# A change to a kernel

A Trainium2 kernel in raw Bass. Each change is traced through the code before it is run; then its result is given, and at the end why.

## The inputs

From the reference program:

~~~python
D_MODEL = 1024
BATCH = 1
SEQ = 128
DEPTH = 2
DEC_BATCH = 1
DEC_SEQ = 512
PAST_LEN = 128
GRID_W = 64
HEAD_DIM = 64
N_HEADS_A = 8
N_KV_HEADS = 2
Q_PER_KV = N_HEADS_A // N_KV_HEADS
N_HEADS_R = 8
D_ATTN = N_HEADS_A * HEAD_DIM
D_KV = N_KV_HEADS * HEAD_DIM
D_RWKV = N_HEADS_R * HEAD_DIM
WINDOW = 128
BLOCK = 128
ROPE_BASE = 10000.0
DECAY_RANK = 64
ICLR_RANK = 64
GATE_RANK = 128
CONV_W = 3
DECAY_SCALE = 0.606531
GN_EPS = 64e-5
N_KEYS = 128
N_EXPERTS = N_KEYS * N_KEYS
PEER_HEADS = 8
PEER_TOPK = 16
D_QUERY = 256
HALF_Q = D_QUERY // 2
PEER_CHUNK = 128
N_MOD = 6
EPS = 1e-6
NEG_INF = -1e30
D_IN = D_ATTN + 2 * D_KV + 3 * D_RWKV + 2 * DECAY_RANK + 2 * ICLR_RANK + GATE_RANK
kernel_name = "hybrid_dit_swa_rwkv7_peer_step"
~~~

The reference program's inputs, by name, type and shape:

~~~text
x_prompt: float32 [1, 128, 1024]
x_sample: float32 [1, 512, 1024]
cache_k: float32 [1, 2, 128, 2, 64]
cache_v: float32 [1, 2, 128, 2, 64]
state_rwkv: float32 [1, 2, 2, 8, 64, 64]
c: float32 [1, 1024]
c_ctx: float32 [1024]
w_mod: float32 [2, 1024, 6144]
b_mod: float32 [2, 6144]
norm1: float32 [2, 1024]
norm2: float32 [2, 1024]
w_in: float32 [2, 1024, 2688]
q_norm: float32 [2, 64]
k_norm: float32 [2, 64]
sink: float32 [2, 8]
conv_rkv: float32 [2, 3, 1536]
w0: float32 [2, 2, 512]
w2: float32 [2, 2, 64, 512]
a0: float32 [2, 2, 512]
a2: float32 [2, 2, 64, 512]
g2: float32 [2, 128, 512]
k_k: float32 [2, 512]
k_a: float32 [2, 512]
r_k: float32 [2, 8, 64]
ln_x_g: float32 [2, 512]
ln_x_b: float32 [2, 512]
w_out: float32 [2, 1024, 1024]
w_query: float32 [2, 1024, 2048]
sub_keys: float32 [2, 2, 128, 128]
expert_u: float32 [2, 16384, 1024]
expert_v: float32 [2, 16384, 1024]
~~~

## The kernel

This version passes the check below. Parts that the changes do not touch are left out, as marked.

~~~python
from contextlib import ExitStack, contextmanager
import numpy as np
import concourse.bass as bass
from concourse import mybir
F32 = mybir.dt.float32
F32R = mybir.dt.float32r
BF16 = mybir.dt.bfloat16
U32 = mybir.dt.uint32
ALU = mybir.AluOpType
ACT = mybir.ActivationFunctionType
AX = mybir.AxisListType
P = 128
D = 1024
KB = D // P
CTX, LAT = 128, 512
T = CTX + LAT
TILES = T // P
HALF = T // 2
LAYERS = 2
HD = 64
HEADS = 8
D_R = 512
RB = D_R // P
IN_BLOCKS = 21
Q_BLOCKS = 16
OUT_BLOCKS = 8
W_BLOCKS = IN_BLOCKS + OUT_BLOCKS + Q_BLOCKS
Z_K, Z_V, Z_RKV, Z_WD, Z_AD, Z_GD = 4, 5, 6, 18, 19, 20
# ... lines 29 to 31 left out
GN_EPS = 64e-5
DECAY = 0.606531
CHUNK = 64
CHUNKS = T // CHUNK
# ... lines 36 to 38 left out
FIRST_SEM = 110
SEGMENTS = ((0, 0, CTX), (1, CTX, T))
# ... lines 41 to 49 left out
def stage(nc, *names):
    sems = [nc.alloc_semaphore(n, num=FIRST_SEM + i) for i, n in enumerate(names)]
    with nc.Block(name="stage_" + names[0], no_gpsimd_drain=True) as block:
        yield (block, *sems)
    nc.all_engine_barrier(sems_to_clear=range(FIRST_SEM, FIRST_SEM + len(sems)))
    for sem in sems:
        nc.release_semaphore(sem)
class Names:
    pass
class Chain:
    def __init__(self, eng, sem, base=0):
        self.eng, self.sem, self.base, self.n = eng, sem, base, 0
# ... lines 62 to 65 left out
    def mark(self, ins):
        self.n += 1
        ins.then_inc(self.sem, 1)
        return self.base + self.n
# ... lines 70 to 80 left out
            def _(sp):
                for dst, src in ((s.x, s.d["x_in"]), (cond, s.d["cond"]), (s.ones, s.d["ones"]), (s.blk, s.d["blk"]),
                                 (s.ident, s.d["ident"])):
                    sp.dma_start(dst[:], src).then_inc(loaded, 16)
                sp.wait_ge(loaded, 80)
            @block.scalar
            def _(act):
                act.wait_ge(loaded, 80)
                nc.scalar.activation(tanh_c[:], cond[:], ACT.Tanh, scale=0.5).then_inc(tanhed, 1)
            @block.vector
            def _(dve):
                link = Chain(dve, chain)
                dve.wait_ge(loaded, 80)
                dve.wait_ge(tanhed, 1)
                link(nc.vector.tensor_scalar(tanh_c[:], tanh_c[:], 0.5, 0.5, ALU.mult, ALU.add))
                link(nc.vector.tensor_tensor(cond[:], cond[:], tanh_c[:], ALU.mult))
                link(nc.vector.tensor_copy(s.silu_parts[:, :, 0:2], cond[:]))
                nc.vector.tensor_tensor(s.silu_parts[:, :, 2:4], cond[:], s.silu_parts[:, :, 0:2].bitcast(F32),
                                        ALU.subtract)
def modulation(nc, s, layer):
    CH = 4
    N = 48 // CH
    W = CH * P
    U = 3
    with ExitStack() as mem:
        w = mem.enter_context(nc.sbuf_tensor("mod_w", [P, U, KB, W], F32))
        w_hi = mem.enter_context(nc.sbuf_tensor("mod_w_hi", [P, U, KB, W], F32R))
        w_lo = mem.enter_context(nc.sbuf_tensor("mod_w_lo", [P, U, KB, W], F32R))
        rows = mem.enter_context(nc.sbuf_tensor("mod_rows", [4, U, W], F32))
        ps = mem.enter_context(nc.psum_tensor("mod_ps", [4, U, W], F32))
        ps_t = mem.enter_context(nc.psum_tensor("mod_ps_t", [P, 48 * 4], F32))
        with stage(nc, "mod_pv", *["mod_w%d" % u for u in range(U)], "mod_hi", "mod_split", "mod_done", "mod_rows", "mod_turned",
# ... lines 113 to 115 left out
            def _(sp):
                sp.dma_start(s.pv[:], s.d["pv"][bass.ds(layer, 1)].rearrange("a p n -> p (a n)")).then_inc(pv_loaded, 16)
                with sp.Fori(0, N // U) as i:
                    for u in range(U):
                        sp.wait_ge(split, i * U + u + 1)
                        sp.dma_start(w[:, u], s.d["w_mod"][bass.ds(layer * N + i * U + u, 1)]
                                     .rearrange("a p k n -> p (a k) n")).then_inc(w_loaded[u], 16)
            @block.scalar
            def _(act):
                act.sem_inc(rows_ready, U)
                def high(n, turn, u):
                    act.wait_ge(w_loaded[u], turn * 16 + 16)
                    act.wait_ge(done, n + 1)
                    nc.scalar.activation(w_hi[:, u], w[:, u], ACT.Copy).then_inc(hi_ready, 1)
# ... lines 130 to 143 left out
            def _(pe):
                pe.sem_inc(done, U)
                pe.sem_inc(turned, U)
                def product(n, u):
# ... lines 148 to 187 left out
def rms_modulate(nc, s, name, gain, shift, hi, lo):
    with ExitStack() as mem:
        sq = mem.enter_context(nc.sbuf_tensor(name + "_sq", [P, 2, T], F32))
        r = mem.enter_context(nc.sbuf_tensor(name + "_r", [P, T], F32))
        h = mem.enter_context(nc.sbuf_tensor(name + "_h", [P, 3, T], F32))
        ps = mem.enter_context(nc.psum_tensor(name + "_ps", [P, 2, 512], F32))
# ... lines 194 to 208 left out
            def _(pe):
                for kb in range(KB):
                    pe.wait_ge(sq_ready, kb + 1)
                    for q in range(2):
                        last = nc.tensor.matmul(ps[:, q, 0:HALF], s.ones[:], sq[:, kb % 2, q * HALF:(q + 1) * HALF],
                                                start=(kb == 0), stop=(kb == KB - 1))
                    last.then_inc(summed, 1)
# ... lines 216 to 239 left out
def matmul_split(nc, out, w_hi, w_lo, hi, lo, first, last):
    terms = ((w_hi, hi), (w_hi, lo), (w_lo, hi))
    for n, (a, b) in enumerate(terms):
        for q in range(2):
            ins = nc.tensor.matmul(out[:, q, 0:HALF], a, b[:, q * HALF:(q + 1) * HALF],
                                   start=(first and n == 0), stop=(last and n == 2))
    return ins
def project(nc, s, name, layer, first_block, n_blocks, unroll, hi, lo, evacuate, scores=None):
    U = unroll
    with ExitStack() as mem:
        raw = mem.enter_context(nc.sbuf_tensor(name + "_raw", [P, U, KB, P], F32))
        w_hi = mem.enter_context(nc.sbuf_tensor(name + "_whi", [P, U, KB, P], F32R))
        w_lo = mem.enter_context(nc.sbuf_tensor(name + "_wlo", [P, U, KB, P], F32R))
        ps = mem.enter_context(nc.psum_tensor(name + "_ps", [P, U, 2, 512], F32))
# ... lines 254 to 258 left out
            def _(sp):
                with sp.Fori(0, n_blocks // U) as i:
                    for u in range(U):
                        sp.wait_ge(split, i * U + u + 1)
                        sp.dma_start(raw[:, u], s.d["w_blocks"][bass.ds(layer * W_BLOCKS + first_block + i * U + u, 1)]
                                     .rearrange("a p k n -> p (a k) n")).then_inc(loaded[u], 16)
# ... lines 265 to 317 left out
def mixer_input(nc, s, layer, hi, lo, cum):
    order = [Z_AD, Z_WD] + [Z_RKV + 4 + b for b in range(4)] + [Z_RKV + 8 + b for b in range(4)] + \
            [Z_RKV + b for b in range(4)] + [Z_K, 0, 1, 2, 3, Z_V, Z_GD]
    N = len(order)
    FIRST = {name: order.index(n) for name, n in (("k", Z_RKV + 4), ("v", Z_RKV + 8), ("r", Z_RKV), ("qk", Z_K))}
    z, rk = s.z, s.rkv
# ... lines 324 to 330 left out
    def column(name, n):
        return s.pvs(name)[:, n:n + 1]
    def halves(ap):
        return ap.rearrange("p (q n) -> p q n", q=2)
    with ExitStack() as mem:
        def sb(name, shape, dt=F32):
            return mem.enter_context(nc.sbuf_tensor("mi_" + name, shape, dt))
        raw = sb("raw", [P, 2, KB, P])
        w_hi, w_lo = sb("w_hi", [P, 2, KB, P], F32R), sb("w_lo", [P, 2, KB, P], F32R)
# ... lines 340 to 343 left out
        squares = (z[:, Z_WD, :], z[:, Z_AD, :], spare[:, 0:T], spare[:, T:2 * T], z[:, Z_GD, :])
        sel = sb("sel", [P, 52])
        root_k, root_q = z[0:8, Z_GD, :], z[0:10, Z_WD, :]
        wide_k, wide_q = z[0:10, Z_V, :], z[0:10, Z_AD, :]
        ps = mem.enter_context(nc.psum_tensor("mi_ps", [P, 2, 2, 512], F32))
        side = mem.enter_context(nc.psum_tensor("mi_side", [P, 2, 2, 512], F32))
# ... lines 350 to 353 left out
        with stage(nc, *["mi_" + n for n in names]) as (block, *sems):
            e = dict(zip(names, sems))
            w_in = (e["w_in0"], e["w_in1"])
            @block.sync
            def _(sp):
                def load(n):
                    sp.dma_start(raw[:, n % 2], s.d["w_blocks"][bass.ds(layer * W_BLOCKS + order[n], 1)]
                                 .rearrange("a p k n -> p (a k) n")).then_inc(w_in[n % 2], 16)
# ... lines 362 to 377 left out
            def _(pool):
                chunks = running.rearrange("p (c t) -> p c t", c=CHUNKS)
                nc.gpsimd.memset(chunks[:, :, 1:], 1.0)
                nc.gpsimd.memset(chunks[:, :, 0:1], 0.0).then_inc(e["running"], 1)
                nc.gpsimd.memset(cum[:, 0:4, :, 0:1], 0.0).then_inc(e["running"], 1)
                nc.gpsimd.memset(cum[:, 4:8, :, CHUNK:], 0.0).then_inc(e["running"], 1)
                pool.wait_ge(e["v_turned"], TILES)
                pool.wait_ge(e["bonus"], 4)
                nc.gpsimd.memset(value, 0.0)
            @block.tensor
            def _(pe):
                mm, tr = nc.tensor.matmul, nc.tensor.transpose
                def project_block(n):
# ... lines 391 to 413 left out
                def summed(squares, b, n):
# ... lines 415 to 490 left out
            def _(act):
                def high(n):
                    act.wait_ge(w_in[n % 2], n // 2 * 16 + 16)
                    if n >= 2:
                        act.wait_ge(e["done"], n - 1)
                    nc.scalar.activation(w_hi[:, n % 2], raw[:, n % 2], ACT.Copy).then_inc(e["hi"], 1)
                def evacuate(n):
# ... lines 498 to 510 left out
                def rates_a(b):
# ... lines 512 to 515 left out
                    for d in range(2):
                        act.wait_ge(e["rate_tanh"], 2 * b + d + 1)
                        nc.scalar.activation(kmod[d][:, b, :], kmod[d][:, b, :], ACT.Copy, bias=0.5,
                                             scale=0.5).then_inc(e["rate_a"], 1)
# ... lines 520 to 534 left out
                for n in range(N):
# ... lines 536 to 545 left out
                    if 4 <= n < 8:
                        b = n - 4
                        act.wait_ge(e["conv"], b + 1)
                        nc.scalar.activation(z[:, 10 + b, :], rk[:, 4 + b, :], ACT.Square,
                                             scale=column("k_k", b)).then_inc(e["kk_sq"], 1)
# ... lines 551 to 557 left out
                    if n in (13, 14):
                        d = n - 13
                        act.wait_ge(e["kka"], 4 * d + 4)
                        for b in range(4):
                            nc.scalar.activation(kmod[d][:, b, :], kmod[d][:, b, :], ACT.Identity, bias=one_ka[:, b:b + 1],
                                                 scale=column("k_a", b)).then_inc(e["kmod"], 1)
# ... lines 564 to 572 left out
            def _(dve):
                v, link = nc.vector, Chain(dve, e["chain"])
                def low(n):
                    dve.wait_ge(e["hi"], n + 1)
                    v.tensor_tensor(w_lo[:, n % 2], raw[:, n % 2], w_hi[:, n % 2].bitcast(F32),
                                    ALU.subtract).then_inc(e["low"], 1)
# ... lines 579 to 587 left out
                v.tensor_scalar(half0[:, 8:16], s.pvs("w0"), 0.5, None, ALU.mult).then_inc(e["small"], 1)
                low(0)
                low(1)
                for n in range(N):
# ... lines 592 to 596 left out
                    if order[n] in conv_out:
                        dve.wait_ge(e["chain"], at)
                        shifted(order[n], 2).then_inc(e["conv"], 1)
                    if 8 <= n < 12:
                        b = n - 8
                        dve.wait_ge(e["rate_c"], 2 * b + 2)
                        for d in range(2):
                            flat = cum[:, 4 * d + b].rearrange("p c t -> p (c t)")
                            flat = flat if d == 0 else flat[:, ::-1]
                            v.tensor_tensor_scan(flat, running, flat, 0.0, ALU.mult,
                                                 ALU.add).then_inc(e["scanned"], 1)
                    if n == 9:
                        dve.wait_ge(e["kk_summed"], 1)
                        v.tensor_scalar(halves(root_k), side[0:8, 0, :, 0:HALF], EPS, None, ALU.add).then_inc(e["kk_ms"], 1)
                        dve.wait_ge(e["kk_sqrt"], 1)
                        v.reciprocal(root_k, root_k).then_inc(e["kk_root"], 1)
                    if n in (10, 11):
                        for b in (2 * (n - 10), 2 * (n - 10) + 1):
                            dve.wait_ge(e["kk_wide"], b + 1)
                            v.scalar_tensor_tensor(halves(kk[:, b, :]), halves(rk[:, 4 + b, :]), column("k_k", b),
                                                   side[:, 1 - b % 2, :, 0:HALF], ALU.mult, ALU.mult).then_inc(e["kk"], 1)
# ... lines 618 to 628 left out
                                                   ALU.mult, ALU.mult).then_inc(e["y"], 1)
                    if n in (14, 15):
                        d = n - 14
                        dve.wait_ge(e["kmod"], 4 * d + 4)
                        at = link.mark(v.tensor_tensor(kmod[d], kmod[d], rk[:, 4:8, :], ALU.mult))
                    if 15 <= n < 19:
                        b = n - 15
                        if b == 0:
                            dve.wait_ge(e["chain"], at)
                        dve.wait_ge(e["y_summed"], b + 1)
                        v.tensor_tensor(halves(rk[:, 4 + b, :]), side[:, 1 - b % 2, :, 0:HALF], halves(value[:, b, :]),
                                        ALU.mult).then_inc(e["bonus"], 1)
                    if n == 19:
                        dve.wait_ge(e["qk_summed"], 1)
                        v.tensor_scalar(halves(root_q), side[0:10, 0, :, 0:HALF], sel[0:10, 50:51], sel[0:10, 51:52], ALU.mult,
                                        ALU.add).then_inc(e["qk_ms"], 1)
                        dve.wait_ge(e["qk_sqrt"], 1)
                        v.reciprocal(root_q, root_q).then_inc(e["qk_root"], 1)
                for b in range(5):
                    dve.wait_ge(e["qk_wide"], b + 1)
# ... lines 649 to 700 stand in the diff
            return mem.enter_context(nc.sbuf_tensor("at_" + name, shape, F32))
        rope = sb("rope", [P, 2, LAT])
        swap = sb("swap", [P, P])
        rot = sb("rot", [P, 5, LAT])
        k_tiles = sb("k_tiles", [P, 7, P])
        v_tiles = sb("v_tiles", [P, 7, P])
        ck = sb("ck", [P, P])
        cv = sb("cv", [P, P])
        with mem.enter_context(ExitStack()) as inner:
            ps = inner.enter_context(nc.psum_tensor("rope_ps", [P, 5, LAT], F32))
            ps_v = inner.enter_context(nc.psum_tensor("rope_psv", [P, 2, 4 * P], F32))
            with stage(nc, "rope_loaded", "rope_kv_out", "rope_rotated", "rope_v_ready", "rope_cos",
                       "rope_chain", "rope_v_taken") as \
                    (block, loaded, kv_out, rotated, v_ready, cos_done, chain, v_taken):
                @block.sync
                def _(sp):
                    for dst, src in ((rope, s.d["rope"]), (swap, s.d["swap"]),
                                     (ck, s.d["cache_k"][bass.ds(layer, 1)].rearrange("a p n -> p (a n)")),
                                     (cv, s.d["cache_v"][bass.ds(layer, 1)].rearrange("a p n -> p (a n)"))):
                        sp.dma_start(dst[:], src).then_inc(loaded, 16)
                    sp.dma_start(s.d["kv_out"][bass.ds(layer, 1)].rearrange("a p b n -> p (a b) n"),
                                 s.z[:, Z_K:Z_V + 1, 0:CTX]).then_inc(kv_out, 16)
                    sp.wait_ge(kv_out, 16)
                @block.tensor
                def _(pe):
                    pe.wait_ge(loaded, 64)
# ... lines 727 to 734 left out
                def _(pool):
                    pool.wait_ge(loaded, 64)
                    pool.wait_ge(rotated, 1)
                    nc.gpsimd.tensor_tensor(s.z[:, 3:5, CTX:T], s.z[:, 3:5, CTX:T], bcast(rope[:, 0], 1, 2),
                                            ALU.mult).then_inc(cos_done, 1)
                @block.scalar
                def _(act):
                    act.wait_ge(v_ready, 1)
                    nc.scalar.activation(v_tiles[:, 0, :], ps_v[:, 0, 0:P], ACT.Copy).then_inc(v_taken, 1)
                    nc.scalar.activation(v_tiles[:, 2:5, :].rearrange("p a n -> p (a n)"), ps_v[:, 0, P:4 * P],
                                         ACT.Copy).then_inc(v_taken, 1)
                    nc.scalar.activation(v_tiles[:, 5, :], ps_v[:, 1, 0:P], ACT.Copy).then_inc(v_taken, 1)
# ... lines 747 to 775 left out
        with nc.Fori(0, TILES) as m:
            with stage(nc, "at_mask", "at_staged", "at_scores", "at_masked", "at_top", "at_exp",
# ... lines 778 to 781 left out
                def _(sp):
                    sp.dma_start(mask[:], s.d["masks"][bass.ds(m, 1)].rearrange("a p n -> p (a n)")).then_inc(mask_in, 16)
                def half(n):
                    return slice((n % 2) * HD, (n % 2) * HD + HD)
# ... lines 786 to 859 left out
def rwkv_stream(nc, s, w, d):
# ... lines 861 to 866 left out
    st.cum = w.cum[:, 4 * d:4 * d + 4]
    def channels(ap):
        return ap.rearrange("p (b t) -> p b t", t=P)
    def blocks(ap):
        return ap.rearrange("p (j t) -> p j t", t=CHUNK)
    home = w.home[d]
    W = home["W"].rearrange("p (n b t) -> p n b t", n=3, t=P)
# ... lines 874 to 885 left out
    st.ps = w.ps[:, 4 * d:4 * d + 4, :]
# ... lines 887 to 894 left out
def rwkv_scan(nc, s, w, layer):
# ... lines 896 to 901 left out
    with stage(nc, *["r%d_%s" % (d, n) for d in range(2) for n in names]) as (block, *sems):
# ... lines 903 to 918 left out
        def _(act):
# ... lines 920 to 928 left out
            def tokens(st, i, n, dst, bank, sign):
                act.wait_ge(st.e["tr_done"], 3 * i + n)
                nc.scalar.activation(dst.rearrange("p (h b) k -> p h b k", h=2),
                                     st.ps[:, bank, :].rearrange("p (b h k) -> p h b k", h=2, k=CHUNK), ACT.Copy,
                                     scale=sign).then_inc(st.e["tr_taken"], 1)
# ... lines 934 to 968 left out
        def _(pool):
# ... lines 970 to 979 left out
            def rk(st, i, n):
# ... lines 981 to 1096 left out
                        v.tensor_tensor(st.state[1 - n], st.ps[:, 1, 0:256], st.sum, ALU.add).then_inc(st.e["chain"], 1)
# ... lines 1098 to 1114 left out
        def _(pe):
            mm, tr = nc.tensor.matmul, nc.tensor.transpose
# ... lines 1117 to 1146 left out
            for i in range(TILES):
# ... lines 1148 to 1216 left out
                for n in range(2):
                    for st in streams:
# ... lines 1219 to 1227 left out
                        else:
                            pe.wait_ge(e["chain"], 1)
# ... lines 1230 to 1242 left out
def rwkv(nc, s, layer, cum):
    with ExitStack() as work:
        def wb(name, *shape):
            return work.enter_context(nc.sbuf_tensor("rw_" + name, [P, *shape], F32))
        w = Names()
        w.cum = cum
        w.masks, w.ident2 = wb("masks", 2, 10, 64), wb("ident2", 64)
        flat = "p b t -> p (b t)"
        bonus = s.rkv[:, 4:8, :].rearrange(flat)
        kv, rates = s.z[:, 4:6, :].rearrange(flat), s.z[:, 18:20, :].rearrange(flat)
        w.home = [{}, {}]
        for d in range(2):
            h = w.home[d]
            for n, name in enumerate(("nb", "GT")):
                h[name] = bonus[:, (2 * d + n) * D_R:(2 * d + n + 1) * D_R]
            h["kt"] = kv[:, d * D_R:(d + 1) * D_R]
            h["state"] = rates[:, d * D_R:(d + 1) * D_R]
            h["init"] = (bonus[:, 4 * D_R:4 * D_R + 256], bonus[:, 4 * D_R + 256:5 * D_R])[d]
            for name in ("aT", "bT", "kT", "rT", "FT", "LT", "PT0", "PT1", "M", "MT", "X", "a_tok", "q1"):
                h[name] = wb("%s%d" % (name, d), D_R)[:]
            h["W"] = wb("W%d" % d, 3 * D_R)[:]
            h["WC"] = wb("WC%d" % d, 16)[:]
        w.ps = work.enter_context(nc.psum_tensor("rw_ps", [P, 8, 512], F32))
        with stage(nc, "rw_loaded") as (block, loaded):
            @block.sync
            def _(sp):
                for dst, src in ((w.masks, s.d["r_masks"]), (w.ident2, s.d["ident2"])):
# ... lines 1270 to 1366 stand in the diff
        keys = mem.enter_context(nc.sbuf_tensor("sub_keys", [P, 2, N_KEYS], F32))
        sc = mem.enter_context(nc.sbuf_tensor("sc", [P, TILES, N_KEYS], F32))
        val = mem.enter_context(nc.sbuf_tensor("sc_val", [P, TILES, TOPK], F32))
        idx = mem.enter_context(nc.sbuf_tensor("sc_idx", [P, TILES, TOPK], U32))
        idle = mem.enter_context(nc.sbuf_tensor("sc_idle", [P, 1], F32))
        ps = mem.enter_context(nc.psum_tensor("score_ps", [P, 2, 8, N_KEYS], F32))
        s.x_away = nc.alloc_semaphore("x_away", num=FIRST_SEM - 2)
        with stage(nc, "keys_loaded") as (block, loaded):
            @block.sync
            def _(sp):
                sp.dma_start(s.d["x_spill"], s.x[:]).then_inc(s.x_away, 16)
                sp.dma_start(keys[:], s.d["sub_keys"][bass.ds(layer, 1)].rearrange("a p c n -> p (a c) n")).then_inc(loaded, 16)
                sp.wait_ge(loaded, 16)
        def evacuate(act, i, u, block_ps, sc_done, sc_taken, chain):
            act.wait_ge(sc_done, i * 2 + u + 1)
            return nc.scalar.activation(q[:, u].rearrange("p (q n) -> p q n", q=2), block_ps[:, :, 0:HALF], ACT.Copy)
        def multiply(pe, i, taken, sc_done, sc_taken, chain):
            for u in range(2):
                pe.wait_ge(taken, i * 2 + 2 + u + 1)
# ... lines 1386 to 1392 left out
            def link(ins=None):
                if ins is not None:
                    counted(ins)
                v.memset(idle[:], 0.0)
# ... lines 1397 to 1419 left out
def experts(nc, s, layer, norm, query):
    H, K = HEADS, TOPK
    B, S, N = 4, 2, 16
    LEAD, ROWS, LAST_ROWS = 6, 3, 2
    CHUNKS = P // N
# ... lines 1425 to 1428 left out
    G = 4
# ... lines 1430 to 1432 left out
    with ExitStack() as mem:
        def sb(name, shape, dt=F32):
            return mem.enter_context(nc.sbuf_tensor("tk_" + name, shape, dt))
        hi, lo = sb("h2_hi", [P, KB, T], F32R), sb("h2_lo", [P, KB, T], F32R)
# ... lines 1437 to 1456 left out
    with ExitStack() as mem:
        def sb(name, shape, dt=F32):
            return mem.enter_context(nc.sbuf_tensor("ex_" + name, shape, dt))
# ... lines 1460 to 1469 left out
    with ExitStack() as mem:
        ps = mem.enter_context(nc.psum_tensor("ex_ps", [P, 8, 512], F32))
# ... lines 1472 to 1479 left out
        with stage(nc, *["ex_" + n for n in names]) as (block, *sems):
# ... lines 1481 to 1486 left out
            def _(sp):
                def load(r):
                    if r < N_KEYS:
                        if r >= 4:
                            sp.wait_ge(e["u_split"], r - 3)
                        sp.dma_start(u_raw[:, r % 4], s.d["expert_u"][bass.ds(layer * N_KEYS + r, 1)]
                                     .rearrange("a p k n -> p (a k) n")).then_inc(u_in[r % 4], 16)
# ... lines 1494 to 1627 left out
            def _(act):
                def high(base, turns, at):
                    act.wait_ge(u_in[at % 4], turns * (TURN // 4 * 16) + (at // 4 + 1) * 16)
                    if at >= 2:
                        act.wait_ge(e["a_done"], base + (at - 1))
                    nc.scalar.activation(u_hi[:, at % 2], u_raw[:, at % 4], ACT.Copy).then_inc(e["u_hi"], 1)
# ... lines 1634 to 1643 left out
                def widen(m, n):
                    act.wait_ge(e["hot"], m * CHUNKS + (n // B + 1))
                    act.wait_ge(e["grid_ps"], m * (P // B) + (n + 1))
                    nc.scalar.activation(on_j[:, n % S], tokens_of(n // B % 2, 1, n % B), ACT.Copy).then_inc(e["onj"], 1)
                def take(m, n):
                    half, at = n // (P // B // 2), n % (P // B // 2)
# ... lines 1650 to 1733 left out
            def _(pool):
                def low(base, at):
                    pool.wait_ge(e["u_hi"], base + (at + 1))
                    nc.gpsimd.tensor_tensor(u_lo[:, at % 2], u_raw[:, at % 4], u_hi[:, at % 2].bitcast(F32),
                                            ALU.subtract).then_inc(e["u_split"], 1)
# ... lines 1739 to 1782 left out
            def _(dve):
# ... lines 1784 to 1859 left out
                def low_wa(i, h, k):
                    dve.wait_ge(e["wa_hi"], i * G + (k + 1))
                    v.tensor_tensor(wa_lo[h][:, k], wa[:, k % 2], wa_hi[h][:, k].bitcast(F32),
                                    ALU.subtract).then_inc(e["wa_split"], 1)
                def add_y(i, b):
# ... lines 1865 to 1868 left out
                    else:
                        v.tensor_tensor(yb, yb, new, ALU.add).then_inc(e["y_added"], 1)
# ... lines 1871 to 1901 left out
                for b in range(KB):
# ... lines 1903 to 1906 left out
                    for c, at, z in SEGMENTS:
                        v.scalar_tensor_tensor(s.x[:, b, at:z], y[:, b, at:z], s.mod[:, 5 * KB + b, c:c + 1],
                                               s.x[:, b, at:z], ALU.mult, ALU.add)
    nc.all_engine_barrier(sems_to_clear=range(FIRST_SEM - 2, FIRST_SEM - 1))
    nc.release_semaphore(s.x_away)
def build(nc, d):
    with ExitStack() as mem:
        def sb(name, *shape):
            return mem.enter_context(nc.sbuf_tensor(name, [P, *shape], F32))
        s = Names()
        s.d = d
        s.x = sb("x", KB, T)
        s.ones, s.blk, s.ident = sb("ones", P), sb("blk", P), sb("ident", P)
        s.silu_parts = mem.enter_context(nc.sbuf_tensor("silu_parts", [P, KB, 4], F32R))
        s.mod, s.gain1, s.gain2 = sb("mod", 48, 2), sb("gain1", KB, 2), sb("gain2", KB, 2)
        s.pv = sb("pv", NPV)
        s.pvs = lambda n: s.pv[:, PV[n][0]:PV[n][1]]
        load_constants(nc, s)
        with nc.Fori(0, LAYERS) as layer:
            modulation(nc, s, layer)
            with ExitStack() as mixers:
# ... lines 1928 to 1943 stand in the diff
            @block.sync
            def _(sp):
                sp.dma_start(d["x_out"], s.x[:]).then_inc(stored, 16)
                sp.wait_ge(stored, 16)
def rope_tables():
    quarter = HD // 4
    freqs = (10000.0 ** (-np.arange(quarter, dtype=np.float32) / np.float32(quarter))).astype(np.float32)
    tok = np.arange(LAT)
    table = np.zeros((HD, 2, LAT), np.float32)
    swap = np.zeros((HD, HD), np.float32)
    for f in range(HD):
        part, i = f // (2 * quarter), f % (2 * quarter)
        pos = (tok // 64 if part == 0 else tok % 64).astype(np.float32)
        ang = pos * freqs[i % quarter]
        table[f, 0], table[f, 1] = np.cos(ang), np.sin(ang)
        if i < quarter:
            swap[f + quarter, f] = -1.0
        else:
            swap[f - quarter, f] = 1.0
# ... lines 1963 to 1978 left out
        before = (a < b) if d == 0 else (a > b)
# ... lines 1980 to 1989 left out
    return np.tile(masks.transpose(2, 0, 1, 3), (2, 1, 1, 1)), np.tile(np.eye(CHUNK, dtype=np.float32), (2, 1))
def layout(x):
# ... lines 1992 to 1995 left out
    def blocks(w, width=P):
# ... lines 1997 to 1999 left out
    w_in = x["w_in"][:, :, np.r_[pairs, 512:x["w_in"].shape[2]]]
# ... lines 2001 to 2026 left out
    sel, wide = np.zeros((P, 52), np.float32), np.zeros((10, 5 * P), np.float32)
# ... lines 2028 to 2038 left out
def kernel(**inputs):
# ... lines 2040 to 2043 left out
    dram = {name: nc.dram_tensor("in_" + name, a.shape, mybir.dt.from_np(a.dtype), kind="ExternalInput").ap()
            for name, a in arrays.items()}
    for name, shape in OUTS.items():
        dram[name] = nc.dram_tensor("out_" + name, shape, F32, kind="ExternalOutput").ap()
    dram["grid"] = nc.dram_tensor("grid_scratch", (2 * TILES, P, N_KEYS, P // 2), F32, kind="Internal").ap()
    dram["act_spill"] = nc.dram_tensor("act_spill", (N_KEYS, P, T), F32, kind="Internal").ap()
    dram["x_spill"] = nc.dram_tensor("x_spill", (P, KB, T), F32, kind="Internal").ap()
    dram["bonus_spill"] = nc.dram_tensor("bonus_spill", (P, RB, T), F32, kind="Internal").ap()
# ... lines 2052 to 2059 left out
~~~

## The check

Each version is built for the chip and then run in the instruction-level simulator with its race detector on. The run must end, and the outputs must be finite and agree with the reference within bounds. A version can fail by a data race, a semaphore race, a deadlock, NaN or inf, wrong values, a read of memory that it has not written, or a refusal by the build. The simulator fills memory that was never written with NaN and refuses most reads of bytes that still belong to an earlier tile.

## Change 1, to the kernel above

~~~diff
--- before.py
+++ after.py
@@ -649,52 +649,6 @@
                     block_z = halves(z[:, qk[b], :])
                     v.scalar_tensor_tensor(block_z, block_z, s.pvs("k_norm" if b == 0 else "q_norm"),
                                            side[:, 1 - b % 2, :, 0:HALF], ALU.mult, ALU.mult).then_inc(e["qk"], 1)
-def head_norm(nc, s, name, blocks, n_blocks, piece, mean_scale, eps, finish):
-    cols = n_blocks * T
-    pieces = cols // piece
-    G = 4
-    GP = pieces // G
-    with ExitStack() as mem:
-        sq = mem.enter_context(nc.sbuf_tensor(name + "_sq", [P, cols], F32))
-        ps = mem.enter_context(nc.psum_tensor(name + "_ps", [P, pieces, 512], F32))
-        with stage(nc, name + "_sq_ready", name + "_summed", name + "_ms", name + "_root", name + "_chain") as \
-                (block, sq_ready, summed, ms_ready, root, chain):
-            def part(ap, g):
-                return ap[:, g * GP * piece:(g + 1) * GP * piece]
-            @block.scalar
-            def _(act):
-                for g in range(G):
-                    nc.scalar.activation(part(sq, g), part(blocks, g), ACT.Square).then_inc(sq_ready, 1)
-                for g in range(G):
-                    act.wait_ge(ms_ready, g + 1)
-                    nc.scalar.activation(part(sq, g), part(sq, g), ACT.Sqrt).then_inc(root, 1)
-            @block.tensor
-            def _(pe):
-                for n in range(pieces):
-                    if n % GP == 0:
-                        pe.wait_ge(sq_ready, n // GP + 1)
-                    last = nc.tensor.matmul(ps[:, n, 0:piece], s.blk[:], sq[:, n * piece:(n + 1) * piece],
-                                            start=True, stop=True)
-                    if n % GP == GP - 1:
-                        last.then_inc(summed, 1)
-            @block.vector
-            def _(dve):
-                link = Chain(dve, chain)
-                for g in range(G):
-                    dve.wait_ge(summed, g + 1)
-                    nc.vector.tensor_scalar(part(sq, g).rearrange("p (n c) -> p n c", n=GP),
-                                            ps[:, g * GP:(g + 1) * GP, 0:piece], mean_scale, eps, ALU.mult,
-                                            ALU.add).then_inc(ms_ready, 1)
-                inverted = []
-                for g in range(G + 1):
-                    if g < G:
-                        dve.wait_ge(root, g + 1)
-                        inverted.append(link.mark(nc.vector.reciprocal(part(sq, g), part(sq, g))))
-                    if g >= 1:
-                        dve.wait_ge(chain, inverted[g - 1])
-                        last = nc.vector.tensor_tensor(part(blocks, g - 1), part(blocks, g - 1), part(sq, g - 1), ALU.mult)
-                link(last)
-                finish(dve, link)
 def attention(nc, s, layer):
     with ExitStack() as mem:
         def sb(name, shape):
@@ -1270,97 +1224,235 @@
                     sp.dma_start(dst[:], src).then_inc(loaded, 16)
                 sp.wait_ge(loaded, 32)
         rwkv_scan(nc, s, w, layer)
-    rwkv_finish(nc, s, layer)
-def rwkv_finish(nc, s, layer):
-    y, bonus = s.x[:, 4:8, :], s.rkv[:, 4:8, :]
-    def pieces(ap, n):
-        return ap[:, n // 2, (n % 2) * HALF:(n % 2 + 1) * HALF]
+def finish_mixer(nc, s, layer, hi, lo):
+    y, bonus, squares, product = s.x[:, 4:8, :], s.rkv[:, 4:8, :], s.mix[:, 0:4, :], s.mix[:, 4:8, :]
+    scaled, gate_g = s.z[:, 10:14, :], s.z[:, 14:18, :]
+    gd, g2, root, wide = s.z[:, Z_GD, :], s.z[:, 4, 0:D_R], s.z[0:8, 18, :], s.z[0:10, 19, :]
+    U = 4
+    def column(name, n):
+        return s.pvs(name)[:, n:n + 1]
+    def halves(ap):
+        return ap.rearrange("p (q n) -> p q n", q=2)
+    def half(ap, q):
+        return ap[:, q * HALF:(q + 1) * HALF]
     with ExitStack() as mem:
-        ps = mem.enter_context(nc.psum_tensor("mean_ps", [P, 8, 512], F32))
-        s.bonus_back, s.x_back = (nc.alloc_semaphore(n, num=FIRST_SEM - 2 + k) for k, n in enumerate(("bonus_back", "x_back")))
-        with stage(nc, "mean_done") as (block, done):
+        raw = mem.enter_context(nc.sbuf_tensor("fm_raw", [P, U, KB, P], F32))
+        w_hi = mem.enter_context(nc.sbuf_tensor("fm_w_hi", [P, U, KB, P], F32R))
+        w_lo = mem.enter_context(nc.sbuf_tensor("fm_w_lo", [P, U, KB, P], F32R))
+        sel = mem.enter_context(nc.sbuf_tensor("fm_sel", [P, 52], F32))
+        ps = mem.enter_context(nc.psum_tensor("fm_ps", [P, 2, 2, 512], F32))
+        side = mem.enter_context(nc.psum_tensor("fm_side", [P, 2, 2, 512], F32))
+        names = ["w_in0", "w_in1", "w_in2", "w_in3", "g2_in", "sel_in", "bonus_in", "x_low_in", "x_high_in", "tanh", "sig",
+                 "attn_hi", "attn_lo_v", "attn_lo_p", "w_hi", "w_lo", "mean", "centred", "sq", "summed", "ms", "sqrt", "root",
+                 "gate", "gate_g", "gated_bonus", "scaled", "wide", "normed", "mixed", "mixed_hi", "mixed_lo", "done", "added"]
+        with stage(nc, *["fm_" + n for n in names]) as (block, *sems):
+            e = dict(zip(names, sems))
+            w_in = [e["w_in%d" % u] for u in range(U)]
             @block.sync
             def _(sp):
-                sp.dma_start(bonus, s.d["bonus_spill"]).then_inc(s.bonus_back, 16)
+                def load(n):
+                    sp.dma_start(raw[:, n % U], s.d["w_blocks"][bass.ds(layer * W_BLOCKS + IN_BLOCKS + n, 1)]
+                                 .rearrange("a p k n -> p (a k) n")).then_inc(w_in[n % U], 16)
+                load(0)
+                sp.dma_start(g2, s.d["g2"][bass.ds(layer, 1)].rearrange("a p n -> p (a n)")).then_inc(e["g2_in"], 16)
+                sp.dma_start(sel[:], s.d["sel"]).then_inc(e["sel_in"], 16)
+                sp.dma_start(wide, s.d["wide"]).then_inc(e["sel_in"], 16)
+                load(1)
+                sp.dma_start(bonus, s.d["bonus_spill"]).then_inc(e["bonus_in"], 16)
+                load(2)
+                load(3)
+                sp.dma_start(s.x[:, 0:4, :], s.d["x_spill"][:, 0:4, :]).then_inc(e["x_low_in"], 16)
+                sp.wait_ge(e["scaled"], RB)
+                sp.dma_start(y, s.d["x_spill"][:, 4:8, :]).then_inc(e["x_high_in"], 16)
+                for n in range(U, OUT_BLOCKS):
+                    sp.wait_ge(e["w_lo"], n - U + 1)
+                    load(n)
             @block.tensor
             def _(pe):
-                for n in range(8):
-                    last = nc.tensor.matmul(ps[:, n, 0:HALF], s.blk[:], pieces(y, n), start=True, stop=True)
-                last.then_inc(done, 1)
+                mm = nc.tensor.matmul
+                def mean(b):
+                    if b >= 2:
+                        pe.wait_ge(e["centred"], b - 1)
+                    for q in range(2):
+                        last = mm(side[:, b % 2, q, 0:HALF], s.blk[:], half(y[:, b, :], q), start=True, stop=True)
+                    last.then_inc(e["mean"], 1)
+                def gate(b):
+                    if b == 0:
+                        pe.wait_ge(e["g2_in"], 16)
+                        pe.wait_ge(e["sig"], 1)
+                    if b < 2:
+                        pe.wait_ge(e["centred"], b + 3)
+                    else:
+                        pe.wait_ge(e["gate_g"], b - 1)
+                        pe.wait_ge(e["gated_bonus"], b - 1)
+                    for q in range(2):
+                        last = mm(side[:, b % 2, q, 0:HALF], g2[:, b * P:(b + 1) * P], half(gd, q), start=True, stop=True)
+                    last.then_inc(e["gate"], 1)
+                def sums():
+                    pe.wait_ge(e["sel_in"], 32)
+                    for b in range(RB):
+                        pe.wait_ge(e["sq"], b + 1)
+                        for q in range(2):
+                            last = mm(ps[0:8, 1, q, 0:HALF], sel[:, 10 * b:10 * b + 8], half(squares[:, b, :], q),
+                                      start=(b == 0), stop=(b == RB - 1))
+                    last.then_inc(e["summed"], 1)
+                def widen(b):
+                    if b < 2:
+                        pe.wait_ge(e["gate_g"], b + 3)
+                        pe.wait_ge(e["gated_bonus"], b + 3)
+                    else:
+                        pe.wait_ge(e["normed"], 2 * b - 2)
+                    for q in range(2):
+                        pe.wait_ge(e["root"], q + 1)
+                        mm(side[:, b % 2, q, 0:HALF], wide[0:8, b * P:(b + 1) * P], half(root, q), start=True,
+                           stop=True).then_inc(e["wide"], 1)
+                def project_block(n, blocks):
+                    u = n % 2
+                    if blocks[0] == 0:
+                        pe.wait_ge(e["w_lo"], n + 1)
+                        if n == 1:
+                            pe.wait_ge(e["ms"], 2)
+                        if n >= 2:
+                            pe.wait_ge(e["added"], n - 1)
+                    for kb in blocks:
+                        if n < 2:
+                            if kb < 2:
+                                pe.wait_ge(e["attn_lo_v"], kb + 1)
+                            elif kb < 4:
+                                pe.wait_ge(e["attn_lo_p"], kb - 1)
+                            else:
+                                pe.wait_ge(e["mixed_lo"], kb - 3)
+                        last = matmul_split(nc, ps[:, u], w_hi[:, n % U, kb], w_lo[:, n % U, kb], hi[:, kb], lo[:, kb],
+                                            kb == 0, kb == KB - 1)
+                    if blocks[-1] == KB - 1:
+                        last.then_inc(e["done"], 1)
+                for b in range(RB):
+                    mean(b)
+                gate(0)
+                gate(1)
+                sums()
+                gate(2)
+                gate(3)
+                project_block(0, range(0, 4))
+                widen(0)
+                widen(1)
+                project_block(1, range(0, 4))
+                widen(2)
+                widen(3)
+                for kb in range(4, KB):
+                    project_block(0, range(kb, kb + 1))
+                    project_block(1, range(kb, kb + 1))
+                for n in range(2, OUT_BLOCKS):
+                    project_block(n, range(KB))
+            @block.scalar
+            def _(act):
+                def weight_high(n):
+                    act.wait_ge(w_in[n % U], n // U * 16 + 16)
+                    if n >= U:
+                        act.wait_ge(e["done"], n - U + 1)
+                    nc.scalar.activation(w_hi[:, n % U], raw[:, n % U], ACT.Copy).then_inc(e["w_hi"], 1)
+                def square(b):
+                    act.wait_ge(e["centred"], b + 1)
+                    nc.scalar.activation(squares[:, b, :], y[:, b, :], ACT.Square).then_inc(e["sq"], 1)
+                def take_gate(b):
+                    act.wait_ge(e["gate"], b + 1)
+                    nc.scalar.activation(halves(gate_g[:, b, :]), side[:, b % 2, :, 0:HALF], ACT.Copy,
+                                         scale=column("ln_g", b)).then_inc(e["gate_g"], 1)
+                def high(b):
+                    act.wait_ge(e["mixed"], b + 1)
+                    nc.scalar.activation(hi[:, 4 + b], product[:, b, :], ACT.Copy).then_inc(e["mixed_hi"], 1)
+                nc.scalar.activation(gd, gd, ACT.Tanh, scale=0.5).then_inc(e["tanh"], 1)
+                for b in range(RB):
+                    nc.scalar.activation(hi[:, b], s.z[:, b, :], ACT.Copy).then_inc(e["attn_hi"], 1)
+                weight_high(0)
+                for b in range(RB):
+                    square(b)
+                take_gate(0)
+                take_gate(1)
+                weight_high(1)
+                for q in range(2):
+                    act.wait_ge(e["ms"], q + 1)
+                    nc.scalar.activation(half(root, q), half(root, q), ACT.Sqrt).then_inc(e["sqrt"], 1)
+                take_gate(2)
+                take_gate(3)
+                weight_high(2)
+                weight_high(3)
+                for b in range(RB):
+                    high(b)
+                for n in range(U, OUT_BLOCKS):
+                    weight_high(n)
+            @block.gpsimd
+            def _(pool):
+                def weight_low(n):
+                    pool.wait_ge(e["w_hi"], n + 1)
+                    nc.gpsimd.tensor_tensor(w_lo[:, n % U], raw[:, n % U], w_hi[:, n % U].bitcast(F32),
+                                            ALU.subtract).then_inc(e["w_lo"], 1)
+                for b in (2, 3):
+                    pool.wait_ge(e["attn_hi"], b + 1)
+                    nc.gpsimd.tensor_tensor(lo[:, b], s.z[:, b, :], hi[:, b].bitcast(F32),
+                                            ALU.subtract).then_inc(e["attn_lo_p"], 1)
+                weight_low(0)
+                for b in range(RB):
+                    pool.wait_ge(e["gate_g"], b + 1)
+                    pool.wait_ge(e["centred"], b + 1)
+                    nc.gpsimd.tensor_tensor(scaled[:, b, :], y[:, b, :], gate_g[:, b, :], ALU.mult).then_inc(e["scaled"], 1)
+                    if b == 1:
+                        weight_low(1)
+                for n in range(2, OUT_BLOCKS):
+                    weight_low(n)
             @block.vector
             def _(dve):
-                dve.wait_ge(done, 1)
-                yq = y.rearrange("p b (q n) -> p (b q) n", q=2)
-                nc.vector.scalar_tensor_tensor(yq, ps[:, :, 0:HALF], -1.0 / HD, yq, ALU.mult, ALU.add)
-    def affine(dve, link):
-        for b in range(RB):
-            last = nc.vector.tensor_scalar(y[:, b, :], y[:, b, :], s.pvs("ln_g")[:, b:b + 1],
-                                           s.pvs("ln_b")[:, b:b + 1], ALU.mult, ALU.add)
-        link(last)
-        dve.wait_ge(s.bonus_back, 16)
-        link(nc.vector.tensor_tensor(y, y, bonus, ALU.add))
-    head_norm(nc, s, "gn", y.rearrange("p b t -> p (b t)"), 4, HALF, 1.0 / HD, GN_EPS, affine)
-    with ExitStack() as mem:
-        g2 = mem.enter_context(nc.sbuf_tensor("gate_w", [P, D_R], F32))
-        ps = mem.enter_context(nc.psum_tensor("gate_ps", [P, 8, 512], F32))
-        with stage(nc, "gate_loaded", "gate_tanh", "gate_ready", "gate_done", "gate_mixed") as \
-                (block, loaded, tanhed, ready, done, mixed):
-            gd = s.z[:, Z_GD, :]
-            @block.sync
-            def _(sp):
-                sp.dma_start(g2[:], s.d["g2"][bass.ds(layer, 1)].rearrange("a p n -> p (a n)")).then_inc(loaded, 16)
-                sp.wait_ge(mixed, 1)
-                sp.dma_start(s.x[:], s.d["x_spill"]).then_inc(s.x_back, 16)
-            @block.scalar
-            def _(act):
-                nc.scalar.activation(gd, gd, ACT.Tanh, scale=0.5).then_inc(tanhed, 1)
-            @block.tensor
-            def _(pe):
-                pe.wait_ge(loaded, 16)
-                pe.wait_ge(ready, 1)
-                for n in range(8):
-                    last = nc.tensor.matmul(ps[:, n, 0:HALF], g2[:, (n // 2) * P:(n // 2 + 1) * P],
-                                            gd[:, (n % 2) * HALF:(n % 2 + 1) * HALF], start=True, stop=True)
-                last.then_inc(done, 1)
-            @block.vector
-            def _(dve):
-                dve.wait_ge(tanhed, 1)
-                nc.vector.tensor_scalar(gd, gd, 0.5, 0.5, ALU.mult, ALU.add).then_inc(ready, 1)
-                dve.wait_ge(done, 1)
-                nc.vector.tensor_tensor(s.mix[:, 4:8, :].rearrange("p b (q n) -> p (b q) n", q=2),
-                                        ps[:, :, 0:HALF], y.rearrange("p b (q n) -> p (b q) n", q=2),
-                                        ALU.mult).then_inc(mixed, 1)
-def split_mix(nc, s, hi, lo):
-    def mixed(b):
-        return s.z[:, b] if b < 4 else s.mix[:, b]
-    with stage(nc, "mix_hi") as (block, hi_ready):
-        @block.scalar
-        def _(act):
-            for b in range(KB):
-                nc.scalar.activation(hi[:, b], mixed(b), ACT.Copy).then_inc(hi_ready, 1)
-        @block.vector
-        def _(dve):
-            for b in range(KB):
-                dve.wait_ge(hi_ready, b + 1)
-                nc.vector.tensor_tensor(lo[:, b], mixed(b), hi[:, b].bitcast(F32), ALU.subtract)
-def output_projection(nc, s, layer, hi, lo):
-    def evacuate(act, i, u, ps):
-        return nc.scalar.activation(s.mix[:, bass.ds(i * 2 + u, 1), :].rearrange("p a (q n) -> p (a q) n", q=2),
-                                    ps[:, :, 0:HALF], ACT.Copy)
-    project(nc, s, "out", layer, IN_BLOCKS, OUT_BLOCKS, 2, hi, lo, evacuate)
-    add_gated(nc, s, "mixed", s.mix, 2 * KB)
-    nc.all_engine_barrier(sems_to_clear=range(FIRST_SEM - 2, FIRST_SEM))
-    for sem in (s.bonus_back, s.x_back):
-        nc.release_semaphore(sem)
-def add_gated(nc, s, name, y, gate):
-    with stage(nc, name + "_chain") as (block, chain):
-        @block.vector
-        def _(dve):
-            dve.wait_ge(s.x_back, 16)
-            for b in range(KB):
-                for c, lo, hi in SEGMENTS:
-                    nc.vector.scalar_tensor_tensor(s.x[:, b, lo:hi], y[:, b, lo:hi], s.mod[:, gate + b, c:c + 1],
-                                                   s.x[:, b, lo:hi], ALU.mult, ALU.add)
+                v = nc.vector
+                def low(b):
+                    dve.wait_ge(e["mixed_hi"], b + 1)
+                    v.tensor_tensor(lo[:, 4 + b], product[:, b, :], hi[:, 4 + b].bitcast(F32),
+                                    ALU.subtract).then_inc(e["mixed_lo"], 1)
+                dve.wait_ge(e["tanh"], 1)
+                v.tensor_scalar(gd, gd, 0.5, 0.5, ALU.mult, ALU.add).then_inc(e["sig"], 1)
+                for b in range(RB):
+                    dve.wait_ge(e["mean"], b + 1)
+                    v.scalar_tensor_tensor(halves(y[:, b, :]), side[:, b % 2, :, 0:HALF], -1.0 / HD, halves(y[:, b, :]),
+                                           ALU.mult, ALU.add).then_inc(e["centred"], 1)
+                    if b < 2:
+                        dve.wait_ge(e["attn_hi"], b + 1)
+                        v.tensor_tensor(lo[:, b], s.z[:, b, :], hi[:, b].bitcast(F32),
+                                        ALU.subtract).then_inc(e["attn_lo_v"], 1)
+                def gated_bonus(b):
+                    dve.wait_ge(e["gate"], b + 1)
+                    dve.wait_ge(e["gate_g"], b + 1)
+                    dve.wait_ge(e["bonus_in"], 16)
+                    v.scalar_tensor_tensor(halves(bonus[:, b, :]), halves(bonus[:, b, :]), column("ln_b", b),
+                                           side[:, b % 2, :, 0:HALF], ALU.add, ALU.mult).then_inc(e["gated_bonus"], 1)
+                gated_bonus(0)
+                gated_bonus(1)
+                dve.wait_ge(e["summed"], 1)
+                for q in range(2):
+                    v.tensor_scalar(half(root, q), ps[0:8, 1, q, 0:HALF], 1.0 / HD, GN_EPS, ALU.mult,
+                                    ALU.add).then_inc(e["ms"], 1)
+                gated_bonus(2)
+                gated_bonus(3)
+                for q in range(2):
+                    dve.wait_ge(e["sqrt"], q + 1)
+                    v.reciprocal(half(root, q), half(root, q)).then_inc(e["root"], 1)
+                for b in range(RB):
+                    dve.wait_ge(e["scaled"], b + 1)
+                    for q in range(2):
+                        dve.wait_ge(e["wide"], 2 * b + q + 1)
+                        v.tensor_tensor(half(product[:, b, :], q), half(scaled[:, b, :], q), side[:, b % 2, q, 0:HALF],
+                                        ALU.mult).then_inc(e["normed"], 1)
+                    if b >= 1:
+                        low(b - 1)
+                    dve.wait_ge(e["normed"], 2 * b + 2)
+                    dve.wait_ge(e["gated_bonus"], b + 1)
+                    v.tensor_tensor(product[:, b, :], product[:, b, :], bonus[:, b, :], ALU.add).then_inc(e["mixed"], 1)
+                low(RB - 1)
+                for n in range(OUT_BLOCKS):
+                    dve.wait_ge(e["done"], n + 1)
+                    dve.wait_ge(e["x_low_in" if n < 4 else "x_high_in"], 16)
+                    for c, q, a, b in ((0, 0, 0, CTX), (1, 0, CTX, HALF), (1, 1, HALF, T)):
+                        last = v.scalar_tensor_tensor(s.x[:, n, a:b], ps[:, n % 2, q, a - q * HALF:b - q * HALF],
+                                                      s.mod[:, 2 * KB + n, c:c + 1], s.x[:, n, a:b], ALU.mult, ALU.add)
+                    last.then_inc(e["added"], 1)
 def query_scores(nc, s, layer, hi, lo, best, best_f):
     with ExitStack() as mem:
         q = mem.enter_context(nc.sbuf_tensor("q_block", [P, 2, T], F32))
@@ -1928,16 +2020,15 @@
                 s.z = mixers.enter_context(nc.sbuf_tensor("z", [P, IN_BLOCKS, T], F32))
                 s.mix = mixers.enter_context(nc.sbuf_tensor("mix", [P, KB, T], F32))
                 s.v_tok = s.z[:, Z_RKV:Z_RKV + 4, :].rearrange("p b t -> p (b t)").rearrange("p (m n) -> p m n", n=D_R)
-                with nc.sbuf_tensor("rk", [P, KB, T], F32) as s.rkv, \
-                        nc.sbuf_tensor("cum", [P, KB, CHUNKS, CHUNK + 1], F32) as cum:
+                s.rkv = mixers.enter_context(nc.sbuf_tensor("rk", [P, KB, T], F32))
+                with nc.sbuf_tensor("cum", [P, KB, CHUNKS, CHUNK + 1], F32) as cum:
                     with nc.sbuf_tensor("h1_hi", [P, KB, T], F32R) as hi, nc.sbuf_tensor("h1_lo", [P, KB, T], F32R) as lo:
                         rms_modulate(nc, s, "n1", s.gain1, 0, hi, lo)
                         mixer_input(nc, s, layer, hi, lo, cum)
                     attention(nc, s, layer)
                     rwkv(nc, s, layer, cum)
                 with nc.sbuf_tensor("m_hi", [P, KB, T], F32R) as hi, nc.sbuf_tensor("m_lo", [P, KB, T], F32R) as lo:
-                    split_mix(nc, s, hi, lo)
-                    output_projection(nc, s, layer, hi, lo)
+                    finish_mixer(nc, s, layer, hi, lo)
             experts(nc, s, layer, lambda hi, lo: rms_modulate(nc, s, "n2", s.gain2, 3 * KB, hi, lo),
                     lambda *to: query_scores(nc, s, layer, *to))
         with stage(nc, "x_stored") as (block, stored):
~~~

### Trace

1. Diff in order.
 - `head_norm` is removed, with its `_sq` buffer, PSUM tile and stage.
 - `rwkv_finish`, `split_mix`, `output_projection` and `add_gated` are replaced by `finish_mixer`: one stage of 34 semaphores; buffers `fm_raw`, `fm_w_hi`, `fm_w_lo`, `fm_sel`; PSUM `ps` and `side`; scratch in `s.z` blocks 4, 10 to 19 and in `s.mix`.
 - `bonus_back` and `x_back` (108 and 109) disappear.
 - `build` keeps `s.rkv` alive through the new stage.

2. Space. Bytes per partition: x 20480, three constants 1536, silu_parts 128, mod 384, gains 128, z 53760, mix 20480, rk 20480, m_hi and m_lo 40960, three weight buffers 16384 each (49152), sel 208. The sum is 207696. The usable space is about 208 KiB, about 212,800, leaving about 5,100 for `pv`, or about 1,280 fp32 columns. `NPV` is in omitted lines; the visible entries are a few columns each. PSUM is two tiles of 4 banks: exactly 8.

3. Removed waits. `x_back` ordered the residual add after the reload; `x_low_in` and `x_high_in` now do that. `bonus_back` is replaced by `dve.wait_ge(e["bonus_in"], 16)`. Semaphores 110 to 143 do not meet `x_away` at 108, allocated later in `query_scores`. No visible line still names the two dropped ones.

4. Scratch contents. `rates` (z 18:20) and `kv` (z 4:6) belonged to the scan, which ends in a stage barrier. `wide` is z[0:10, 19], 640 columns, matching (10, 5 * P); `g2` takes 512 columns of block 4. `gd` (block 20) and z 0:4 (attention output) were read at this point before too. `gate_g`, `scaled`, `squares` and `product` are each written before being read, as step 7 onward shows.

5. Loads. `sel_in` takes two DMAs and is waited at 32, the full sum. `w_in[u]` has one load outstanding: load(4) waits `w_lo` 1, whose pool op waited `w_hi` 1, which waited `w_in0` 16. Could raw or w_hi be overwritten early? weight_high(4) waits `w_in0` 32, hence after weight_low(0), and `done` 1, hence after project 0. weight_low(4) waits `w_hi` 5, so w_lo slot 0 is free by then. Trip 7 repeats this with `w_lo` 4 and `done` 4.

6. `side` banks. mean(2) waits `centred` 1, mean(3) 2. gate(0) waits `centred` 3 and gate(1) 4, so means 2 and 3 have been read. gate(2) needs `gate_g` 1 and `gated_bonus` 1; gate(3) needs 2 and 2. Can ACT and DVE read one gate bank together? `gated_bonus` has `dve.wait_ge(e["gate_g"], b + 1)`, so DVE follows ACT. widen(0) needs 3 and 3, widen(1) 4 and 4; widen(2) needs `normed` 2, widen(3) 4, exactly the reads of the previous tenant.

7. `ps` banks. sums fills banks 2 and 3 on partitions 0 to 7; project 1 takes them after `ms` 2. Project 0 owns banks 0 and 1. Its accumulation is suspended across widen and project 1, but those go to other banks, so no `start` clears its bits. n >= 2 waits `added` n-1: n=2 needs 1, n=7 needs 6. `added` rides on the last of three DVE ops; VectorE is strict FIFO, so the earlier reads precede it.

8. The reload of y. DMA into x[:, 4:8] waits `scaled` 4. Does this also cover ACT's `square` reads? scaled(3) waits `gate_g` 4, needing gate(3), which PE issues after `sums` waited `sq` 4. The squares are therefore ordered by semaphores, not by queue position. The means are covered by `centred` 4.

9. In-place chains. root: ms on DVE, then `sqrt` on ACT after `ms` q+1, then reciprocal after `sqrt`, then PE after `root` 2 for the second half. product: two `normed`, then `dve.wait_ge(e["normed"], 2 * b + 2)` before the add on the same engine; b=0 gives 2, b=3 gives 8. bonus is guarded by `gated_bonus` b+1. gd: tanh, `sig`, then PE. Each same-engine read after write carries a semaphore.

10. hi and lo. For kb 0 and 1 PE waits `attn_lo_v`, for 2 and 3 `attn_lo_p` 1 and 2, for 4 to 7 `mixed_lo` 1 to 4. DVE and Pool increment separate semaphores, so no count can be met by the wrong op. Each lo waited for its hi.

11. Deadlock walk. ACT: tanh, attn_hi, weight_high(0), squares, gates 0 and 1. DVE's centring needs only tanh, mean and attn_hi. PE reaches sums after `centred` 4, then gate(2) after gated_bonus(0). DVE does ms after `summed`, then gated_bonus 2 and 3; ACT does sqrt once ms is in, then gates 2 and 3. Reciprocals follow gated_bonus(3), which needs gate 4; PE issues that before widen. Project 1 needs `w_lo` 2, after Pool's scaled(1), which needs only `gate_g` 2. widen(3) needs `normed` 4; DVE reaches it before low(0), which itself needs high(0) after weight_high(3). Loads 2 and 3 are issued without a wait. SP's hold on `scaled` 4 needs `gate_g` 4, already reachable. No cycle appears.

12. Arithmetic. The old result was ((y·r·ln_g + ln_b) + bonus)·gate. The new one is (y·ln_g·gate)·r + (bonus + ln_b)·gate, which is equal. Variance uses 1/HD and GN_EPS as before. Is `sel[:, 10 * b:10 * b + 8]` a plain head sum? The mixer adds only EPS to `side[0:8]` for kk, and rescales the qk sums in a separate op, which suggests ones; the defining lines are omitted. The residual segments 0:128, 128:320 and 320:640 read ps columns 0:128, 128:320 and 0:320: correct.

13. Operand rules. Pool touches only SBUF. Each DVE op has at most one PSUM tensor. All operands start at partition 0. Matmuls write 320 columns within one bank. ACT Copy is used with a per-partition `scale`; the Trainium skill says ACTIVATE takes scale as an immediate or a [128,1] pointer, and gives Copy special operand handling without detail.

14. Weighing. No unordered pair, unmet wait or unwritten read was found. The riskiest new access is the y reload over data ACT, Pool and PE read; `sp.wait_ge(e["scaled"], RB)` closes it through `gate_g` and `sq`. Residual doubt lies in the omitted `sel`/`wide` contents, `NPV` and Copy's scale operand. A pass is expected.

Verdict before the run: it passes the check (chance of passing: 83 in 100).

### Result

The version passed the check. It also gave the right result on a Trainium2 chip.

## Why change 1 passed

A near version failed with a data race:

~~~text
PsumBankConflict: PSUM bank conflict (core 0): DVE READ(fm_side) and the earlier Activation READ(fm_side) both use PSUM bank 4, partitions 0-31, and nothing orders them: the earlier instruction is Activation instruction #407 and engine DVE is only synchronized with Activation instructions through #399.
Prior Instruction I-10066 : ACT Activation wait:S[fm_gate]>=1 out=[dt.float32@z_set+8960:[[13440, 128], [1, 640]]] in=[dt.float32@fm_side_set:[[2048, 128], [512, 2], [1, 320]], 0, dt.float32@pv_set+74:[[146, 128], [1, 1]], 0] func=ActivationFunctionType.Copy  update:S[fm_gate_g]++1
[cut]
~~~

From that version to this one:

~~~diff
--- before.py
+++ after.py
@@ -1420,4 +1420,5 @@
                 def gated_bonus(b):
                     dve.wait_ge(e["gate"], b + 1)
+                    dve.wait_ge(e["gate_g"], b + 1)
                     dve.wait_ge(e["bonus_in"], 16)
                     v.scalar_tensor_tensor(halves(bonus[:, b, :]), halves(bonus[:, b, :]), column("ln_b", b),
~~~

Each `side` bank has two readers after a gate product: ACT's `take_gate(b)` and DVE's `gated_bonus(b)`. Both wait for the same `fm_gate` count, so that count alone sets no order between them. The line that does is `dve.wait_ge(e["gate_g"], b + 1)`, because `gate_g` is incremented by the ACT read itself.

The near version differs only by lacking that line. Its message names the ACT Copy waiting on `S[fm_gate]>=1`, which writes z at 8960 (block 14 × 640, so `gate_g` block 0), and a DVE read of `fm_side`, both in bank 4. `ps` fills four banks, consistent with bank 4 being `side[:, 0, 0]`. The DVE operation is likely `gated_bonus(0)`; the part of the message shown prints no DVE instruction.

The rule comes from the message and from the Trainium skill's PSUM page: two engines may not use one bank in the same quadrant at once, two reads included. The page measured ScalarE-read with VectorE-read collisions as a hardware error. No chip run of the near version is shown.

The next PE write to a bank that held a gate product is held separately: `gate(2)`, `gate(3)`, `widen(0)` and `widen(1)` wait for both `gate_g` and `gated_bonus`. `gate(0)` and `gate(1)` follow means and wait for `centred`; `widen(2)` and `widen(3)` follow earlier widens and wait for `normed`.

The trace in hindsight. The forecast was right. Step 6 decided it: it asked whether ACT and DVE can read one gate bank together and closed that with the deciding line.

Step 11 leaves out a wait where it says scaled(1) "needs only `gate_g` 2": the Pool loop also has `pool.wait_ge(e["centred"], b + 1)`. That wait adds no condition there, since `gate_g` 2 follows `gate(1)`, which waits for `centred` 4.

Step 2 left `NPV` open. The message shows a `pv` row of 146 columns, 584 bytes; 207696 + 584 = 208280, which is about 4,500 below the usable space of about 212,800. Steps 12 and 13 rested partly on omitted or undetailed matters, the `sel` and `wide` contents and Copy's pointer scale. The pass and the chip result settle both for this kernel.

To carry over. When a fused stage gives one PSUM bank, in the same quadrant, to readers on both ACT and DVE, check that something orders the two reads, such as one reader waiting, directly or through another engine's wait, for a count the other reader increments; a shared wait on the producing matmul does not order two reads.
